# A change to a kernel

A Trainium2 kernel in raw Bass. Each change is traced through the code before it is run; then its result is given, and at the end why.

## The inputs

From the reference program:

~~~python
D_MODEL = 1024
BATCH = 1
SEQ = 256
DEPTH = 2
HEAD_DIM = 64
N_HEADS = D_MODEL // HEAD_DIM
D_FF = 4 * D_MODEL
DECAY_LORA = 64
AAA_LORA = 64
GATE_LORA = 160
N_SHIFT_MIX = 6
BLOCK_Q = 128
N_A_LAYERS = DEPTH // 2
N_B_LAYERS = DEPTH - N_A_LAYERS
NORM_EPS = 1e-6
GN_EPS = 64e-5
N_MIXERS = 2
NEG = -1e30
D_FF_2 = 4 * D_MODEL
RET_HEADS = 4
RET_DK = D_MODEL // RET_HEADS
RET_DV = 2 * RET_DK
RET_CHUNK = 128
RET_THETA = 10000.0
RET_IN = 2 * RET_HEADS * RET_DK + 2 * RET_HEADS * RET_DV
MOBA_HEADS = 8
MOBA_DH = D_MODEL // MOBA_HEADS
MOBA_BLOCK = 256
MOBA_TOPK = 3
MOBA_QCHUNK = 8
ROPE_THETA = 500000.0
ROPE_DIM = MOBA_DH // 4
MOBA_IN = 3 * MOBA_HEADS * MOBA_DH
_drawn_inputs = setup_inputs
def setup_inputs(seed=0):
    out = dict(first_inputs(seed))
    for name, value in second_inputs(seed + 1).items():
        if name != "x":
            out[name + "_2"] = value
    return out
def setup_inputs(seed=0):
    import zlib
    import numpy as np
    out = dict(_drawn_inputs(seed))
    spreads = {}
    factors = {'rwkv_w1': 8.0,
     'rwkv_w2': 8.0,
     'rwkv_a0': 2.977,
     'rwkv_a1': 3.052,
     'rwkv_a2': 3.171,
     'rwkv_k_k': 4.025,
     'rwkv_lnx_w': 2.787,
     'rwkv_lnx_b': 5.155,
     'kv_norm_g': 2.99,
     'k_norm_g': 5.84,
     'attn_norm_g': 5.918,
     'q_norm_g': 6.089,
     'ln_mlp_post_1_2': 2.787,
     'ln_mix_post_1_2': 2.904}
    for name, (base, spread) in spreads.items():
        noise = np.random.default_rng([zlib.crc32(name.encode()), seed]).standard_normal(out[name].shape)
        drawn = base * np.exp(spread * noise) if base else spread * noise
        out[name] = __import__('jax').numpy.asarray(drawn.astype(out[name].dtype))
    for name, factor in factors.items():
        out[name] = (out[name] * factor).astype(out[name].dtype)
    return out
~~~

## The kernel

This version passes the check below. Parts that the changes do not touch are left out, as marked.

~~~python
from contextlib import ExitStack
import numpy as np
import concourse.bass as bass
from concourse import mybir
F32 = mybir.dt.float32
F32R = mybir.dt.float32r
ACT = mybir.ActivationFunctionType
ALU = mybir.AluOpType
AXX = mybir.AxisListType.X
P = 128
D = 1024
T = 256
FF = 4096
MT = T // P
KT = D // P
RAW_RING, SPLIT_RING = 4, 2
UK, UN = 4, 512
NH = 16
# ... lines 19 to 25 left out
GEMMS = [("k", 8, 2), ("v", 8, 2), ("r", 8, 2), ("rwo", 8, 2), ("mlp0", 0, 0),
         ("fk", 8, 2), ("fq", 8, 2), ("fv", 8, 2), ("fo", 8, 2), ("mlp1", 0, 0),
         ("rq", 8, 2), ("rk", 8, 2), ("rv", 8, 4), ("rg", 8, 4), ("reo", 16, 2), ("mlp2", 0, 0),
         ("mq", 8, 2), ("mk", 8, 2), ("mv", 8, 2), ("mo", 8, 2), ("mlp3", 0, 0)]
READER = {"r": "act", "k": "act", "v": "act", "rwo": "sum", "fk": "act", "fv": "act", "fq": "act",
          "fo": "sum", "rq": "dve", "rk": "dve", "rv": "act", "rg": "act", "reo": "sum",
          "mq": "dve", "mk": "dve", "mv": "act", "mo": "sum"}
MLP_STEPS = FF // UN
MLP_UNITS = 4 * MLP_STEPS
def plan():
    u0, chunk0, u, g = {}, {}, 0, 0
    readers = []
    for name, kt, nn in GEMMS:
# ... lines 39 to 43 left out
        u += nn * kt // UK
# ... lines 45 to 50 left out
U0, CHUNK0, READ_COUNT, UNITS = plan()
VECS = ["rwkv_norm_g", "mu0", "mu1", "mu2", "mu3", "mu4", "mu5", "w0", "a0", "k_k", "k_a", "r_k",
        "kv_norm_g", "k_norm_g", "attn_norm_g", "q_norm_g", "mlp_norm_g0", "mlp_norm_g1",
        "ln_mix_pre_0", "ln_mlp_pre_0", "ln_mix_pre_1", "ln_mlp_pre_1"]
ROWS = ["lnx_w", "lnx_b", "ln_mix_post_0", "ln_mlp_post_0", "ln_mix_post_1", "ln_mlp_post_1"]
TURNS = [("rwkv", "rwkv_norm_g", 8, True, 0), ("rwo", None, 8, False, 0), ("mlp0", "mlp_norm_g0", 8, True, 0),
         ("kv", "kv_norm_g", 8, True, 0), ("attn", "attn_norm_g", 8, False, 1), ("fo", None, 8, False, 0),
         ("mlp1", "mlp_norm_g1", 8, True, 0), ("ret", "ln_mix_pre_0", 8, True, 0), ("reo", None, 16, False, 0),
# ... lines 59 to 63 left out
    for name, _, kt, norm, _ in TURNS:
# ... lines 65 to 72 left out
RESIDUALS = {"rwkv": 0, "mlp0": 4, "kv": 8, "mlp1": 12, "ret": 16, "mlp2": 20, "moba": 24, "mlp3": 28}
ROOTS = {"rwkv": 0, "kv": 1, "ret": 2, "moba": 3}
FEEDS = ("rwo", "mlp0", "kv", "attn", "mlp1", "ret", "mlp2", "moba", "mlp3")
def turn_bank(name, b):
    return (6, 7, 4, 5)[b] if name in FEEDS else 4 + b % 4
def constants():
# ... lines 79 to 94 left out
    c["head_spread"] = (i[:, None] == (32 * (h // 2 % 4) + 2 * (h // 8) + h % 2)[None, :]).astype(f)
# ... lines 96 to 118 left out
def build(nc, a, out):
    with ExitStack() as ctx:
# ... lines 121 to 125 left out
        raw = sb("raw", [P, RAW_RING, UK, UN])
        whi = sb("whi", [P, SPLIT_RING, UK, UN], F32R)
        wlo = sb("wlo", [P, SPLIT_RING, UK, UN], F32R)
# ... lines 129 to 200 left out
        ones, mids = at(24064, P), small[:, 104:120].unsqueeze(2)
        SPREAD = at(23040, KT, P)
        fK, fKP, fV, fQ = at(0, KT, T), at(8240, NH, T), at(12336, MT, D), at(14384, KT, T)
        fSQ, negc, frn = at(16432, KT, T), at(18480, T), at(18736, T)
        fQ2 = [fQ, fSQ]
# ... lines 206 to 253 left out
        beta_prod, beta_ready, turn_prod, ti_ready, tt_ready, corner_prod, corner_ready, p1_prod, p1_ready, \
            t12_prod, t12_ready, t22_ready = (sem(n) for n in (
                "beta_prod", "beta_ready", "turn_prod", "ti_ready", "tt_ready", "corner_prod",
# ... lines 257 to 275 left out
        def _(sp):
# ... lines 277 to 303 left out
            for name, kt, nn in GEMMS:
                if kt:
                    for i in range(nn * kt // UK):
# ... lines 307 to 323 left out
        def _(act):
# ... lines 325 to 330 left out
            def hi_upto(n):
                while done[0] < min(n, UNITS):
                    hi_unit(done[0])
                    done[0] += 1
# ... lines 335 to 357 left out
            def turn_hi(name, banks=None):
                i = TI[name]
                _, g, kt, _, half = TURNS[i]
                for b in banks or range(kt // 2):
# ... lines 362 to 365 left out
                    if g is None:
                        act.activation(XH[:, half * KT + 2 * b:half * KT + 2 * b + 2], src, ACT.Copy)\
                            .then_inc(turned_hi, 1)
                        continue
                    for j in range(2):
                        k = 2 * b + j
                        ins = act.activation(XH[:, half * KT + k], src[:, j], ACT.Copy, scale=gain(g, k))
                    ins.then_inc(turned_hi, 1)
            def read_chunk(name, n, put, ahead=False):
                g, kt = CHUNK0[name] + n, dict((q[0], q[1]) for q in GEMMS)[name]
                ue = U0[name] + (n + 1) * kt // UK
                hi_upto(ue + 1)
                act.wait_ge(unit_used, ue)
                if ahead:
                    hi_upto(ue + 2)
                for j in range(2):
                    put(n, j, psum[(g % 2) * 2 + j]).then_inc(acc_read["act"], 1)
# ... lines 383 to 385 left out
            def squared_and_scaled(dst, g):
                def put(n, j, b):
                    k = 4 * n + 2 * j
                    ins = act.activation(fSQ[:, k:k + 2], b[:, :].rearrange("p (a t) -> p a t", a=2), ACT.Square)
                    if n == 1 and j == 1:
                        ins.then_inc(sq_ready, 1)
                    for e in range(2):
                        ins = act.activation(dst[:, k + e], b[:, e * T:(e + 1) * T], ACT.Copy, scale=gain(g, k + e))
                    return ins
                return put
# ... lines 396 to 453 left out
            def head_squares(i, src):
                act.activation(KKSQ if i == 0 else fSQ, src, ACT.Square).then_inc(sq_ready, 1)
            def head_roots(i):
                act.wait_ge(sums_ms, i + 1)
                r = rn if i == 0 else frn
# ... lines 459 to 465 left out
                        for m in range(MT):
                            c0, c1 = (0, P) if m == 0 else (P, 3 * P)
                            ins = act.activation(E[:, h % 2, c0:c1], L[:, h % 2, c0:c1], ACT.Exp,
                                                 bias=att_nmax[:, h % 4, m:m + 1],
                                                 accum_out=att_sum[:, h % 16, m:m + 1])
                        ins.then_inc(expd, 1)
                    if h >= 1:
                        g = h - 1
                        act.wait_ge(e_turned, a0 + g + 1)
                        if g >= 2:
                            act.wait_ge(av_prod, a0 + g - 1)
                        act.activation(PT[:, g % 2], psum[2 + g % 2][:, 0:384], ACT.Copy).then_inc(pt_ready, 1)
# ... lines 478 to 496 stand in the diff
            hi_upto(3)
            read_chunk("k", 0, by_feature(kT))
            hi_upto(4)
            mix_to_hi(2, 1)
            read_chunk("k", 1, by_feature(kT))
            hi_upto(6)
            act.wait_ge(lora1, 2)
            for q, (dst, func) in enumerate(((tw, ACT.Tanh), (ta, ACT.Copy))):
                for e in range(2):
                    ins = act.activation(dst[e * LORA:(e + 1) * LORA, :], psum[4][q * LORA:(q + 1) * LORA, 0:T], func)
                ins.then_inc(lora1_act, 1)
            mix_to_hi(4, 0)
            read_chunk("v", 0, by_token_plain(V))
# ... lines 510 to 536 left out
            read_chunk("v", 1, by_token_plain(V))
# ... lines 538 to 544 left out
            read_chunk("r", 0, by_feature(rT))
# ... lines 546 to 559 left out
            def norm_root(r):
                act.wait_ge(gn_ms, r + 1)
                act.activation(gn_var, gn_var, ACT.Sqrt).then_inc(gn_sd, 1)
            def group_norm(r):
                norm_square(r)
                norm_root(r)
            for c in range(2):
                if c:
                    corner(1)
                else:
                    act.wait_ge(kappa_ready, 1)
                for i in range(5):
                    for f in range(2):
                        act.wait_ge(half_prod, 10 * c + 2 * i + f + 1)
                        act.activation(PM[c][:, f], psum[4 + f][:, :].rearrange("p (h s) -> p h s", h=KT), ACT.Copy)\
                            .then_inc(half_ready, 1)
                    if c == 0 and i == 3:
# ... lines 577 to 586 stand in the diff
                        .then_inc(p1_ready, 1)
                for f in range(2):
                    act.wait_ge(doubled, 10 * c + 8 + f + 1)
                    act.activation(PM[c][HD:P, f], TT_[HD:P, f], ACT.Copy).then_inc(t22_ready, 1)
                for f in range(2):
                    act.wait_ge(t12_prod, 2 * c + f + 1)
                    act.activation(PM[c][0:HD, f], psum[6 + f][0:HD, :].rearrange("p (h s) -> p h s", h=KT),
                                   ACT.Copy, scale=-1.0).then_inc(t12_ready, 1)
                if c == 0:
                    act.wait_ge(bonus_sum, 1)
                    act.activation(rn, psum[7][:, 0:T], ACT.Copy).then_inc(bonus_copied, 1)
                for g in range(4):
                    G_ = 4 * c + g
# ... lines 600 to 602 left out
                        act.wait_ge(bonus_turned, 1)
                        for q in range(2):
                            act.activation(
                                bonus[:, q * NH:(q + 1) * NH].rearrange("p (b j f) -> p j b f", b=2, j=4),
                                psum[7][:, T + q * P:T + (q + 1) * P].rearrange("p (j w) -> p j w", j=4)[:, :, 0:4]
                                .rearrange("p j (b f) -> p j b f", b=2), ACT.Copy).then_inc(bonus_read, 1)
                    if c == 0:
                        act.wait_ge(keys_turned, g + 1)
                        act.activation(KB, psum[6][:, :].rearrange("p (h s) -> p h s", h=4), ACT.Copy)\
                            .then_inc(keys_ready, 1)
                    if c and g == 3:
                        norm_root(2)
                    act.wait_ge(sa_prod, G_ + 1)
# ... lines 616 to 621 stand in the diff
                    group_norm(0)
            turn_hi("rwo", (0, 1))
            group_norm(3)
            hi_upto(U0["rwo"] + 3)
            turn_hi("rwo", (2, 3))
            hi_upto(U0["rwo"] + 4 + 1)
            turn_hi("mlp0", (0, 1))
            hi_upto(U0["rwo"] + 4 + 2)
            turn_hi("mlp0", (2, 3))
            mlp(0, "kv")
# ... lines 632 to 642 stand in the diff
            act.wait_ge(fox_in, 16 * 3)
            act.activation(WFH, wf.rearrange("p k n -> p (k n)"), ACT.Copy).then_inc(wf_hi, 1)
            hi_upto(U0["fq"] + 3)
            head_roots(1)
            act.wait_ge(sums_ready, 2)
            read_chunk("fq", 0, squared_and_scaled(fQ, "q_norm_g"), True)
            read_chunk("fq", 1, squared_and_scaled(fQ, "q_norm_g"), True)
            hi_upto(U0["fv"] + 3)
            head_roots(2)
            act.wait_ge(f_abs, 1)
            act.activation(fl[0:NH, :], fl[0:NH, :], ACT.Exp, scale=-1.0).then_inc(f_abs, 1)
            act.wait_ge(f_abs, 2)
            act.activation(fl[0:NH, :], fl[0:NH, :], ACT.Ln, bias=1.0).then_inc(f_ln, 1)
            act.wait_ge(rstd_done, NORM0[TI["kv"]] + 1)
            read_chunk("fv", 0, by_token(fV), True)
            fetch(ACT.Exp)
            read_chunk("fv", 1, by_token(fV))
            attention(0, NH, fL, fE, fPT, "fo")
            turn_hi("fo", (0, 1, 2))
            hi_upto(U0["fo"] + 2)
            turn_hi("fo", (3,))
            hi_upto(U0["fo"] + 4 + 1)
            turn_hi("mlp1", (0, 1))
            hi_upto(U0["fo"] + 4 + 2)
            turn_hi("mlp1", (2, 3))
            fetch(ACT.Sqrt)
            mlp(1, "ret")
            square("ret", 0)
            square("ret", 1)
            turn_hi("ret", (2, 3))
            square("ret", 2)
            square("ret", 3)
            root("ret")
            hi_upto(U0["rv"])
            act.wait_ge(rstd_done, NORM0[TI["ret"]] + 1)
            for n in range(4):
                read_chunk("rv", n, by_token(rV), True)
            for n in range(4):
                read_chunk("rg", n, by_token(rG, ACT.Silu), n < 3)
# ... lines 682 to 705 left out
            hi_upto(U0["mq"] + 2)
# ... lines 707 to 709 left out
            hi_upto(U0["mq"] + 3)
# ... lines 711 to 713 left out
            read_chunk("mv", 0, by_token(mV))
            fetch(ACT.Exp)
            read_chunk("mv", 1, by_token(mV))
# ... lines 717 to 728 left out
        def _(dve):
# ... lines 730 to 739 left out
            def lo_upto(n):
                while done[0] < min(n, UNITS):
                    lo_unit(done[0])
                    done[0] += 1
            def stats(name):
# ... lines 745 to 753 left out
                if name in ("mlp0", "mlp1"):
                    last = dve.reciprocal(norm_w, norm_v)
                elif name in ("mlp2", "mlp3"):
# ... lines 757 to 769 left out
            def turn_lo(name, banks=None):
                i = TI[name]
                _, g, kt, _, half = TURNS[i]
                for b in banks or range(kt // 2):
                    dve.wait_ge(turned_hi, SPLIT0[i] + b + 1)
                    src = bank_kt(turn_bank(name, b))
                    k = half * KT + 2 * b
                    if g is None:
# ... lines 778 to 784 left out
            def residual_chunks(name, after):
                for n in range(2):
                    g, kt = CHUNK0[name] + n, 8
                    ue = U0[name] + (3 + n if name == "rwo" else (n + 1) * kt // UK)
# ... lines 789 to 795 left out
            def mlp(i, after):
# ... lines 797 to 809 left out
                for j in range(MLP_STEPS):
# ... lines 811 to 817 left out
                    for f in range(UK):
# ... lines 819 to 859 left out
            def head_means(i, scale, eps):
                r, bank = (rn, 2) if i == 0 else (frn, 4)
                dve.wait_ge(sums_ready, i + 1)
                dve.tensor_scalar(r, psum[bank][:, 0:T], scale, eps, ALU.mult, ALU.add).then_inc(sums_ms, 1)
            def head_inverses(i):
                r = rn if i == 0 else frn
# ... lines 866 to 869 left out
            def head_sums(i, scale, eps):
                head_means(i, scale, eps)
                head_inverses(i)
# ... lines 873 to 918 left out
            def mix_to_lo(j, order, half):
                dve.wait_ge(mix_hi, j)
                s = slice(half * KT, (half + 1) * KT)
                dve.tensor_tensor(XL[:, s], XM[order % 2], XH[:, s].bitcast(F32), ALU.subtract).then_inc(mix_lo, 1)
            def first_to_lo(b):
                dve.wait_ge(first_hi, b + 1)
                s = slice(2 * b, 2 * b + 2)
                dve.tensor_tensor(XL[:, s], XM[0][:, s], XH[:, s].bitcast(F32), ALU.subtract).then_inc(first_lo, 1)
            for b in range(4):
                s = slice(2 * b, 2 * b + 2)
                dve.wait_ge(hT_ready, b + 1)
                dve.tensor_tensor(xxT[:, s, 1:T], hT[:, s, 0:T - 1], hT[:, s, 1:T], ALU.subtract)
                step(dve.tensor_scalar(xxT[:, s, 0:1], hT[:, s, 0:1], -1.0, None, ALU.mult))
# ... lines 932 to 940 stand in the diff
            dve.wait_ge(first_lo, 4)
            mix(2, 3)
            lo_upto(4)
            mix_to_lo(1, 2, 1)
            mix(3, 4)
            lo_upto(5)
            dve.wait_ge(mix_lo, 1)
            mix(4, 0)
            lo_upto(6)
            dve.wait_ge(lora1, 2)
            mix(5, 5)
            mix_to_lo(2, 4, 0)
# ... lines 953 to 969 left out
            step(dve.tensor_copy(mids, Lx[:, :, HD:HD + 1]))
            mid2 = mids.rearrange("p (k c) o -> p k (c o)", c=2)
            step(dve.tensor_tensor(state_scale, Lc[:, :, 0, P], mid2[:, :, 0], ALU.subtract))
            step(dve.tensor_tensor(state_scale, state_scale, mid2[:, :, 1], ALU.add))
            dve.tensor_tensor(Lx, Lx, mids.broadcast_to((P, 2 * KT, LW)), ALU.subtract).then_inc(centred, 1)
# ... lines 975 to 1003 left out
            def prepare(c):
# ... lines 1005 to 1007 left out
                for f in range(2):
                    dve.wait_ge(turn_prod, 2 * c + f + 1)
                    step(dve.tensor_tensor(TI_[:, f], bank8(6 + f), eight(0), ALU.mult))
                    dve.tensor_tensor(TI_[:, f], TI_[:, f], eight(1), ALU.add).then_inc(ti_ready, 1)
                for f in range(2):
                    dve.wait_ge(ti_ready, 2 * c + f + 1)
                    dve.transpose(TT_[:, f], TI_[:, f]).then_inc(tt_ready, 1)
            def level(c, i, work):
# ... lines 1016 to 1026 left out
                work(i)
# ... lines 1028 to 1045 left out
            def group_norm(r, part):
                y2 = Y[:, r // 2, (r % 2) * UN:(r % 2 + 1) * UN]
                y = y2.rearrange("p (h d) -> p h d", h=8)
                if part == 0:
                    dve.wait_ge(y_ready, 2 * r + 2)
                    step(dve.tensor_reduce(gn_mean, y, AXX, ALU.add))
                    step(dve.tensor_scalar(gn_mean, gn_mean, 1.0 / HD, None, ALU.mult))
                elif part == 1:
                    dve.tensor_tensor(y, y, gn_mean.unsqueeze(2).broadcast_to((P, 8, HD)), ALU.subtract)\
                        .then_inc(y_centred, 1)
                elif part == 2:
                    dve.wait_ge(y_squared, r + 1)
                    step(dve.tensor_reduce(gn_var, YQS[r].rearrange("p (h d) -> p h d", h=8), AXX, ALU.add))
                    dve.tensor_scalar(gn_var, gn_var, 1.0 / HD, GN_EPS, ALU.mult, ALU.add).then_inc(gn_ms, 1)
                elif part == 3:
                    dve.wait_ge(gn_sd, r + 1)
                    step(dve.reciprocal(gn_var, gn_var))
                    step(dve.tensor_tensor(y, y, gn_var.unsqueeze(2).broadcast_to((P, 8, HD)), ALU.mult))
                elif part == 4:
                    dve.wait_ge(gate_ready, r + 1)
                    step(dve.tensor_tensor(y2, y2, G[:, r // 2, (r % 2) * UN:(r % 2 + 1) * UN], ALU.mult))
                else:
                    v = W[:, (r % 2) * UN:(r % 2 + 1) * UN] if r >= 2 else V[:, 0, r * UN:(r + 1) * UN]
                    dve.tensor_tensor(y2, y2, v, ALU.add)\
                        .then_inc(y_done, 1)
            def first_work(i):
                for q in {0: (0,), 4: (1,)}.get(i, ()):
                    dve.wait_ge(acc_read["act"], READ_COUNT[CHUNK0["r"] + q][1])
                    s = slice(q * KT, (q + 1) * KT)
                    dve.tensor_tensor(AR[:, s, 1], r16[:, s], E1[:, s, 1:LW], ALU.mult).then_inc(rho_ready, 1)
                if i == 4:
                    dve.wait_ge(rho_ready, 2)
                    dve.wait_ge(kappa_ready, 1)
                    dve.wait_ge(lo_done, U0["rwo"])
                    for p in range(KT):
                        ins = dve.scalar_tensor_tensor(BONUS[:, p].rearrange("p (c t) -> p c t", c=2),
                                                       AR[:, 2 * p:2 * p + 2, 1], gain("r_k", p),
# ... lines 1083 to 1090 stand in the diff
            dve.wait_ge(kappa_ready, 1)
            for c in range(2):
                if c:
                    prepare(1)
                for i in range(5):
                    level(c, i, norm_work if c else first_work)
                for g in range(4):
                    pair_mask(c, g)
                    if c == 0 and g:
                        state(g - 1)
                        if g < 3:
                            lo_upto(U0["rwo"] + g)
# ... lines 1103 to 1122 stand in the diff
            residual_chunks("rwo", "mlp0")
            lo_upto(U0["mlp0"] + 2)
            turn_lo("mlp0", (2, 3))
            mlp(0, "kv")
            lo_upto(U0["fk"] + 3)
# ... lines 1128 to 1137 stand in the diff
            lo_upto(U0["fq"] + 4)
            def normed_keys(b):
                dve.wait_ge(rn_spread, 4 + b + 1)
                for f in range(2):
                    s = slice(f * HD, (f + 1) * HD)
                    ins = dve.tensor_tensor(fKP[s, 2 * b + f:NH:8], bank_kt(4 + b)[s], fK[s, b:KT:4], ALU.mult)
                ins.then_inc(spread_read, 1)
            def normed_queries(b):
                dve.wait_ge(rn_spread, 8 + b + 1)
                for f in (1, 0):
                    s = slice(f * HD, (f + 1) * HD)
                    ins = dve.tensor_tensor(fQ2[f][s, b:KT:4], bank_kt(4 + b)[s], fQ[s, b:KT:4], ALU.mult)
                ins.then_inc(spread_read, 1)
            dve.wait_ge(zeroed, 1)
            dve.wait_ge(acc_read["act"], READ_COUNT[CHUNK0["fk"] + 1][1])
            normed_keys(0)
            normed_keys(1)
            lo_upto(U0["fv"] + 1)
            normed_keys(2)
            normed_keys(3)
            lo_upto(U0["fv"] + 2)
# ... lines 1159 to 1168 left out
            lo_upto(U0["fv"] + 3)
# ... lines 1170 to 1175 left out
            lo_upto(U0["fv"] + 4)
            dve.wait_ge(acc_read["act"], READ_COUNT[CHUNK0["fq"] + 1][1])
            for b in range(4):
                normed_queries(b)
            lo_upto(U0["fo"] + 1)
            attention(0, NH, 1.0 / 8, fL, fCAUSAL, HD, fO, "fo")
            residual_chunks("fo", "mlp1")
            lo_upto(U0["mlp1"] + 2)
            turn_lo("mlp1", (2, 3))
            mlp(1, "ret")
            stats("ret")
            lo_upto(U0["rq"] + 3)
# ... lines 1188 to 1193 left out
            for i, (name, dst) in enumerate((("rq", rQ), ("rk", rK))):
# ... lines 1195 to 1249 left out
            lo_upto(U0["mq"] + 2)
            turn_lo("moba", (2, 3))
            lo_upto(U0["mq"] + 3)
            stats("moba")
            lo_upto(U0["mq"] + 4)
# ... lines 1255 to 1276 left out
            for i, (name, src, after) in enumerate((("mq", mQ, "mk"), ("mk", mK, "mv"))):
# ... lines 1278 to 1287 left out
            post_norm(2, U0["mo"] + 4, 0, 0)
            turn_lo("mlp3", (0, 1))
            lo_upto(U0["mlp3"] + 2)
            turn_lo("mlp3", (2, 3))
            mlp(3, None)
            post_norm(3, U0["mlp3"] + MLP_UNITS, 2, 1)
        @block.gpsimd
        def _(pool):
            pool.wait_ge(const_in, 16 * (len(CONST_KEEP) - 2))
            pool.wait_ge(sums_ready, 1)
            pool.dma_start(SPREAD0.rearrange("p k f -> p (k f)"), a["head_spread"]).then_inc(spread_in, 16)
            pool.wait_ge(prepared, 4)
            pool.wait_ge(exps_ready, 2)
# ... lines 1301 to 1306 stand in the diff
                        if i >= 2:
                            pool.wait_ge(half_prod, 10 * c + 2 * (i - 2) + f + 1)
                        pool.tensor_tensor(MBM[c][i % 2][:, f], MB[:, f], masks[:, 2 + i:3 + i].broadcast_to((P, KT, HD)),
                                           ALU.mult).then_inc(level_masked, 1)
            def gate(r):
                c, cols, n = r // 2, slice((r % 2) * UN, (r % 2 + 1) * UN), 3 * r
                v, gt = V[:, c, cols], G[:, c, cols]
                w = W[:, cols] if c else v
                bs = bonus[:, c * NH + (r % 2) * 8:c * NH + (r % 2) * 8 + 8]
                if c == 0:
                    pool.wait_ge(y_prod, 2 * r + 2)
                    pool.wait_ge(state_prod, 2 * r + 2)
                else:
# ... lines 1320 to 1347 left out
            pool.dma_start(SPREAD.rearrange("p k f -> p (k f)"), a["head_spread"]).then_inc(spread_in, 16)
# ... lines 1349 to 1371 left out
        def _(pe):
# ... lines 1373 to 1389 left out
            def feed(name, f):
                pe.wait_ge(residual, RESIDUALS[name] - 2 * (1 - f))
                turn(name, X, (2 * f, 2 * f + 1))
            def feed_by_rows(name):
# ... lines 1394 to 1397 left out
                            k = 2 * b + j
                            ins = pe.transpose(psum[turn_bank(name, b)][:, j * T + m * P:j * T + (m + 1) * P],
                                               X[:, m, k * P:(k + 1) * P], ident[:, :])
                        if m:
                            ins.then_inc(turned, 1)
                feed(name, 1)
            def spread_row(col, bank, c0, rows):
                for m in range(MT):
                    ins = pe.matmul(psum[bank][0:rows, c0 + m * P:c0 + (m + 1) * P],
                                    col[:, m:m + 1].broadcast_to((P, rows)), ident[:, :], start=(m == 0), stop=(m == 1))
                return ins
            def passes(out_, x, w, xs, ws, start, stop_=False):
                (xh, xl), (wh, wl) = x, w
# ... lines 1411 to 1433 stand in the diff
                        first, last = kt == 0, kt == kts - 1
                        x = half * KT + kt
                        if form == "token":
                            for m in range(MT):
                                ins = passes(psum[(g % 2) * 2 + m][:, :], (XH, XL), (whi, wlo),
                                             (slice(None), x, slice(m * P, (m + 1) * P)),
                                             (slice(None), s, k), first, last)
                        else:
                            for f in range(UK):
                                o = psum[(g % 2) * 2 + f // 2][:, (f % 2) * T:(f % 2 + 1) * T]
                                ins = passes(o, (whi, wlo), (XH, XL),
                                             (slice(None), s, k, slice(f * P, (f + 1) * P)),
                                             (slice(None), x), first and f % 2 == 0, last and f % 2 == 1)
                    if by_rows and kg == kts // UK - 1:
                        for m in range(MT):
                            for k in range(UK):
                                x = half * KT + kg * UK + k
                                ins = passes(psum[(g % 2) * 2 + m][:, :], (XH, XL), (whi, wlo),
                                             (slice(None), x, slice(m * P, (m + 1) * P)),
                                             (slice(None), s, k), False, k == UK - 1)
                            if m == 0:
                                ins.then_inc(half_done, 1)
                    ins.then_inc(unit_used, 1)
            def split_ready(name, fed=True):
                def ready(b):
                    if b == 1 and not fed:
                        feed(name, 1)
                    pe.wait_ge(turned_lo, SPLIT0[TI[name]] + b + 1)
                return ready
            def mlp(i, after):
                b, name, t0 = U0[f"mlp{i}"], f"mlp{i}", 4 * MLP_STEPS * i
                def up(u, j, kg):
                    pe.wait_ge(lo_done, u + 1)
                    for f in range(UK):
                        t = 4 * j + f
                        bank = psum[up_bank(t)]
                        if kg == 0 and t >= 4:
                            pe.wait_ge(up_sum, t0 + t - 3)
                        if t == 2 and kg == 0 and i < 2:
                            feed(name, 1)
                        for k2 in range(0, UK, 2):
                            kt = kg * UK + k2
# ... lines 1476 to 1484 left out
                        if kg and f < UK - 1:
                            ins.then_inc(up_done, 1)
                    ins.then_inc(unit_used, 1)
                def down(u, n, j):
# ... lines 1489 to 1492 left out
                    by_rows = end and n == 1 and after is None
                    for q in range(UK * MT):
                        k, m = (q % UK, q // UK) if by_rows else (q // MT, q % MT)
                        if end and n == 1 and after and q == UK:
                            feed(after, 0)
                        ins = passes(psum[2 + 2 * n + m][:, :], (XH, XL), (whi, wlo),
                                     (slice(None), KT + 4 * (j % 2) + k, slice(m * P, (m + 1) * P)),
                                     (slice(None), u % SPLIT_RING, k), j == 0 and k == 0, end and k == UK - 1)
                        if by_rows and q == UK - 1:
# ... lines 1502 to 1512 left out
            def head_sums(i, sq):
                pe.wait_ge(sq_ready, i + 1)
                for p in range(KT):
                    q, j = p // 4, p % 4
                    ins = pe.matmul(psum[4 if i else 2][32 * j:32 * j + 32, 0:T], keep["head_window"][:, 14 - 2 * q:46 - 2 * q],
                                    sq[:, p], start=(q == 0), stop=(q == 1 and i == 0))
                if i:
                    pe.wait_ge(rstd_done, NORM0[TI["kv"]] + 1)
                    for m in range(MT):
                        ins = pe.matmul(psum[4][:, m * P:(m + 1) * P], norm_w[:, m:m + 1].broadcast_to((P, P)),
                                        ident[:, :], start=False, stop=(m == 1))
                ins.then_inc(sums_ready, 1)
            def head_spread(i, r):
                pe.wait_ge(rn_ready, i + 1)
                pe.wait_ge(spread_in, 16 if i == 0 else 32)
                for p in range(KT):
                    q, j = p // 4, p % 4
                    rows = slice(32 * j, 32 * j + 32)
                    ins = pe.matmul(psum[4 + j][:, q * T:(q + 1) * T], (SPREAD if i else SPREAD0)[rows, p], r[rows],
                                    start=(q == 0), stop=(q == 1))
                    if q:
                        ins.then_inc(rn_spread, 1)
# ... lines 1535 to 1574 left out
            def att_ready(a0, name, O):
                def ready(b):
# ... lines 1577 to 1580 left out
                return ready
# ... lines 1582 to 1597 left out
            chunk("k", 0, "feature", 0, ready=lambda b: pe.wait_ge(first_lo, b + 1))
            pe.wait_ge(lora_in, 16 * 16)
            chunk("k", 1, "feature", 0)
            pe.wait_ge(mixed, 3)
            decay_and_rate()
            chunk("v", 0, "token", 1, ready=lambda b: pe.wait_ge(mix_lo, 1))
            def low_rank(q, w2, t1):
                for half in range(2):
                    if q == 0:
                        pe.wait_ge(lora1_act, 2)
                    else:
                        pe.wait_ge(lora2_read, 2 * half + 2)
                    for j in range(2):
                        for e in range(2):
                            b = 2 * half + e
# ... lines 1613 to 1622 left out
            head_sums(0, KKSQ)
            low_rank(1, a2s, ta)
            pe.wait_ge(sums_ms, 1)
            chunk("v", 1, "token", 1)
            def key_spread():
                pe.wait_ge(lora2_read, 8)
                head_spread(0, rn)
# ... lines 1630 to 1640 left out
            chunk("r", 0, "feature", 0, ready=lambda b: pe.wait_ge(mix_lo, 2), mids=((2, key_spread), (4, gates)))
# ... lines 1642 to 1673 left out
            def r_tiles():
                g = CHUNK0["r"] + 1
                pe.wait_ge(acc_read["act"], READ_COUNT[g - 2][1])
                for kt in range(KT):
                    u, k = U0["r"] + 2 + kt // UK, kt % UK
                    pe.wait_ge(lo_done, u + 1)
                    for f in range(UK):
# ... lines 1681 to 1684 left out
                    if k == UK - 1:
# ... lines 1686 to 1719 left out
            for c in range(2):
                if c:
                    prepare(1)
                for i in range(5):
                    for f in range(2):
                        n = 10 * c + 2 * i + f
                        if i == 0:
                            pe.wait_ge(ti_ready, 2 * c + f + 1)
# ... lines 1728 to 1846 left out
            for kg in range(2):
                for n in range(2):
                    g, u = CHUNK0["rwo"] + n, U0["rwo"] + 2 * kg + n
                    if kg == 0:
                        pe.wait_ge(acc_read["act"], READ_COUNT[g - 2][1])
                    pe.wait_ge(lo_done, u + 1)
                    for k in range(UK):
                        kt = kg * UK + k
                        if n == 0 and k % 2 == 0:
                            rwo_ready(kt // 2)
                        if n == 1 and kt == 7:
                            feed("mlp0", 0)
                        for m in range(MT):
                            ins = passes(psum[(g % 2) * 2 + m][:, :], (XH, XL), (whi, wlo),
                                         (slice(None), kt, slice(m * P, (m + 1) * P)), (slice(None), u % SPLIT_RING, k),
                                         kt == 0, kt == KT - 1)
                    ins.then_inc(unit_used, 1)
            mlp(0, "kv")
# ... lines 1865 to 1872 stand in the diff
                pe.wait_ge(fox_in, 16 * 3)
                pe.wait_ge(wf_lo, 1)
                for k in range(KT):
                    cols = slice(k * NH, (k + 1) * NH)
                    pe.matmul(psum[5][0:NH, :], WFH[:, cols], XHL[:, k].rearrange("p h t -> p (h t)"), start=(k == 0),
                              stop=False)
                    pe.matmul(psum[5][0:NH, 0:T], WFL[:, cols], XH[:, k], start=False, stop=(k == KT - 1))
                spread_row(norm_rstd, 6, 0, NH).then_inc(f_prod, 1)
# ... lines 1881 to 1899 stand in the diff
            for n in range(4):
                chunk("rv", n, "token")
            for n in range(3):
                chunk("rg", n, "token")
            def ret_scores(h):
                for m in range(MT):
                    o = psum[4 + h][:, 0:T] if m == 0 else psum[4 + h][:, T:T + P]
                    for e in range(2):
                        ins = pe.matmul(o, rK[:, h, e, m * P:(m + 1) * P], rQ[:, h, e, m * P:T],
                                        start=(m == 0 and e == 0), stop=(m == 1 and e == 1))
                ins.then_inc(scores, 1)
            def ret_values(h):
                pe.wait_ge(decayed, 2 if h == 0 else 4)
# ... lines 1913 to 1923 left out
            chunk("rg", 3, "token")
# ... lines 1925 to 1933 left out
            chunk("reo", 0, "token", kts=2 * KT, ready=reo_ready)
            chunk("reo", 1, "token", kts=2 * KT, by_rows=True)
            feed_by_rows("mlp2")
            mlp(2, None)
            feed_by_rows("moba")
            def rope_swap(i, name, src):
                pe.wait_ge(acc_read["dve"], READ_COUNT[CHUNK0[name] + 1][1])
                pe.wait_ge(moba_in, 16 * 4)
                for b in range(4):
                    if i:
                        pe.wait_ge(roped, b + 1)
                    for j in range(2):
                        ins = pe.matmul(psum[4 + b][0:ROPE, j * T:(j + 1) * T], mSWAP, src[:, 2 * b + j],
                                        start=(j == 0), stop=(j == 1))
                    ins.then_inc(rope_swapped, 1)
            chunk("mq", 0, "feature", ready=split_ready("moba"))
# ... lines 1950 to 1956 stand in the diff
            chunk("mv", 0, "token")
            rope_swap(1, "mk", mK)
            chunk("mv", 1, "token")
            pe.wait_ge(acc_read["act"], READ_COUNT[CHUNK0["mv"]][1])
            pe.wait_ge(roped, 8)
            attention(NH, MOBA_H, MOBA_D, lambda h: mQ[:, h], lambda h: mK[:, h], mE, mPT, mV, "mo", mO)
            chunk("mo", 0, "token", ready=att_ready(NH, "mo", mO))
            chunk("mo", 1, "token", by_rows=True)
            feed_by_rows("mlp3")
            mlp(3, None)
def pack(w):
    k, n = w.shape
    return w.reshape(k // 512, UK, P, n // UN, UN).transpose(3, 0, 2, 1, 4).reshape(-1, P, UK * UN)
# ... lines 1970 to 1978 left out
def laid_out(i):
    f = {k: np.asarray(v) for k, v in i.items()}
    o = {"x": f["x"].reshape(MT, P, D).transpose(1, 0, 2)}
    per = {"rwkv_norm_g": f["rwkv_norm_g"][0], "w0": f["rwkv_w0"][0], "a0": f["rwkv_a0"][0],
           "k_k": f["rwkv_k_k"][0], "k_a": f["rwkv_k_a"][0], "r_k": f["rwkv_r_k"][0],
           "kv_norm_g": f["kv_norm_g"], "k_norm_g": f["k_norm_g"], "attn_norm_g": f["attn_norm_g"][0],
# ... lines 1985 to 1998 left out
    ret, mo = f["w_in_0_2"], f["w_in_1_2"]
    w = {"r": f["rwkv_w_rkv"][0, 0], "k": f["rwkv_w_rkv"][0, 1], "v": f["rwkv_w_rkv"][0, 2],
         "rwo": f["rwkv_w_o"][0], "fk": f["kv_w"][:, :D], "fv": f["kv_w"][:, D:2 * D],
         "fq": f["attn_w_q"][0], "fo": f["attn_w_o"][0],
         "rq": ret[:, :D][:, cols], "rk": ret[:, D:2 * D][:, cols], "rv": ret[:, 2 * D:4 * D], "rg": ret[:, 4 * D:],
         "reo": f["w_out_0_2"], "mq": mo[:, :D], "mk": mo[:, D:2 * D], "mv": mo[:, 2 * D:], "mo": f["w_out_1_2"]}
# ... lines 2005 to 2021 left out
~~~

## The check

Each version is built for the chip and then run in the instruction-level simulator with its race detector on. The run must end, and the outputs must be finite and agree with the reference within bounds. A version can fail by a data race, a semaphore race, a deadlock, NaN or inf, wrong values, a read of memory that it has not written, or a refusal by the build. The simulator fills memory that was never written with NaN and refuses most reads of bytes that still belong to an earlier tile. The race detector takes semaphore waits and drains, with what follows from them, as order. Queue order serves between TensorE's matmuls and transposes, except in the row-tile case below; on another engine it does not order a compute instruction's write after an earlier compute instruction's read, whatever the distance. It also counts as data races, when nothing orders them, two engines on one PSUM bank and 32-partition quadrant, reads included; two matmuls from different row tiles of one tiling mode into one bank and quadrant; and two Pool instructions in which different Q7 cores both read or both write the same 16 partitions, the cores being counted from each operand's start partition. A wait on an engine's compute instruction covers its earlier compute instructions. Most reads of SBUF or PSUM bytes last written under another tensor's name are refused, padding included.

## Change 1, to the kernel above

~~~diff
--- before.py
+++ after.py
@@ -478,19 +478,23 @@
             act.wait_ge(vecs_in, 16)
             act.wait_ge(eps_ready, 1)
             norm_first()
-            for b in range(4):
-                if b == 1:
-                    hi_upto(1)
+            def first_turned(b):
                 act.wait_ge(turned, b + 1)
                 for j in range(2):
                     k = 2 * b + j
                     ins = act.activation(hT[:, k], bank_kt(4 + b)[:, j], ACT.Copy, scale=gain("rwkv_norm_g", k))
                 ins.then_inc(hT_ready, 1)
-            for b in range(4):
-                if b == 2:
-                    hi_upto(2)
+            def first_to_hi(b):
                 act.wait_ge(first_mixed, b + 1)
                 act.activation(XH[:, 2 * b:2 * b + 2], XM[0][:, 2 * b:2 * b + 2], ACT.Copy).then_inc(first_hi, 1)
+            first_turned(0)
+            hi_upto(1)
+            first_to_hi(0)
+            for b in range(1, 4):
+                first_turned(b)
+            hi_upto(2)
+            for b in range(1, 4):
+                first_to_hi(b)
             def mix_to_hi(order, half):
                 act.wait_ge(mixed, order)
                 act.activation(XH[:, half * KT:(half + 1) * KT], XM[order % 2], ACT.Copy).then_inc(mix_hi, 1)
@@ -577,10 +581,8 @@
                         read_chunk("r", 1, by_feature(rT))
                     if c == 0 and i == 4:
                         hi_upto(U0["rwo"] + 2)
-                    if c and i == 2:
+                    if c and i == 4:
                         norm_square(1)
-                    if c and i == 4:
-                        norm_root(1)
                 for f in range(2):
                     act.wait_ge(p1_prod, 2 * c + f + 1)
                     act.activation(X2[HD:P, f], psum[4 + f][HD:P, :].rearrange("p (h s) -> p h s", h=KT), ACT.Copy)\
@@ -616,6 +618,8 @@
                     act.activation(SA[g % 2], psum[4][:, 256:512], ACT.Copy).then_inc(sa_ready, 1)
                     act.wait_ge(y_prod, G_ + 1)
                     act.activation(Y[:, c, g * 256:(g + 1) * 256], psum[5][:, 0:256], ACT.Copy).then_inc(y_ready, 1)
+                    if c and g == 0:
+                        norm_root(1)
                     if c and g == 2:
                         norm_square(2)
                 if c == 0:
@@ -632,11 +636,10 @@
             turn_hi("kv", (2, 3))
             hi_upto(U0["fk"] + 3)
             turn_hi("attn")
-            read_chunk("fk", 0, squared_and_scaled(fK, "k_norm_g"))
-            hi_upto(U0["fk"] + 4)
+            read_chunk("fk", 0, squared_and_scaled(fK, "k_norm_g"), True)
+            hi_upto(U0["fk"] + 5)
             for q in range(4):
                 square("kv", q)
-            hi_upto(U0["fk"] + 5)
             fetch(ACT.Sqrt)
             root("kv")
             read_chunk("fk", 1, squared_and_scaled(fK, "k_norm_g"), True)
@@ -932,9 +935,11 @@
                 mix_tiles(0, 2, range(2 * b, 2 * b + 2)).then_inc(first_mixed, 1)
                 if b == 0:
                     lo_upto(1)
-                else:
-                    first_to_lo(b - 1)
-            lo_upto(2)
+                    first_to_lo(0)
+                if b == 2:
+                    first_to_lo(1)
+                    lo_upto(2)
+                    first_to_lo(2)
             first_to_lo(3)
             mix(1, 1)
             lo_upto(3)
@@ -1083,8 +1088,8 @@
                                                        k16[:, 2 * p:2 * p + 2], ALU.mult, ALU.mult)
                     ins.then_inc(bonus_prod, 1)
             def norm_work(i):
-                if i != 2:
-                    group_norm(1, min(i, 3) if i < 2 else i - 1)
+                for r, part in {0: ((0, 3),), 1: ((0, 4), (0, 5)), 2: ((1, 0),), 3: ((1, 1),)}.get(i, ()):
+                    group_norm(r, part)
             dve.wait_ge(prepared, 4)
             prepare(0)
             lo_upto(12)
@@ -1103,20 +1108,19 @@
                         else:
                             group_norm(0, 0)
                             group_norm(0, 1)
+                    elif g == 0:
+                        group_norm(1, 2)
                     elif g == 2:
-                        group_norm(1, 4)
-                        group_norm(1, 5)
+                        for part in range(3, 6):
+                            group_norm(1, part)
                     elif g == 3:
                         for part in range(6):
                             group_norm(2, part)
                 if c == 0:
                     state(3)
-                    for part in range(2, 6):
-                        group_norm(0, part)
-            for part in range(3):
-                group_norm(3, part)
+                    group_norm(0, 2)
             turn_lo("rwo", (0, 1))
-            for part in range(3, 6):
+            for part in range(6):
                 group_norm(3, part)
             lo_upto(U0["rwo"] + 3)
             turn_lo("rwo", (2, 3))
@@ -1128,10 +1132,9 @@
             turn_lo("attn")
             lo_upto(U0["fk"] + 5)
             stats("kv")
-            lo_upto(U0["fq"] + 1)
+            lo_upto(U0["fq"] + 2)
             dve.wait_ge(wf_hi, 1)
             dve.tensor_tensor(WFL, wf.rearrange("p k n -> p (k n)"), WFH.bitcast(F32), ALU.subtract).then_inc(wf_lo, 1)
-            lo_upto(U0["fq"] + 2)
             head_means(1, 1.0 / HD, 0.0)
             lo_upto(U0["fq"] + 3)
             head_inverses(1)
@@ -1301,6 +1304,7 @@
             pool.tensor_tensor(k16, k16, E2[:, :, 1:LW], ALU.mult).then_inc(kappa_ready, 1)
             def level_masks(c):
                 masks = keep["scan_masks"][:, :].rearrange("p (i s) -> p i s", s=HD)
+                pool.wait_ge(ti_ready, 2 * c + 2)
                 for i in range(1, 5):
                     for f in range(2):
                         pool.wait_ge(beta_ready, 2 * c + f + 1)
@@ -1411,23 +1415,24 @@
                 pe.matmul(out_, xh[xs], wh[ws], start=start, stop=False)
                 pe.matmul(out_, xh[xs], wl[ws], start=False, stop=False)
                 return pe.matmul(out_, xl[xs], wh[ws], start=False, stop=stop_)
-            def chunk(name, n, form, half=0, kts=KT, ready=None, mid=None, by_rows=False, mids=()):
+            def chunk(name, n, form, half=0, kts=KT, ready=None, by_rows=False, mids=()):
                 g = CHUNK0[name] + n
                 if g >= 2 and READ_COUNT[g - 2][0] != "sum":
                     who, c = READ_COUNT[g - 2]
                     pe.wait_ge(acc_read[who], c)
                 for kg in range(kts // UK):
                     u = U0[name] + n * (kts // UK) + kg
+                    for first_kt, work in mids:
+                        if first_kt == kg * UK:
+                            work()
                     pe.wait_ge(lo_done, u + 1)
                     s = u % SPLIT_RING
                     for k in range(UK):
                         kt = kg * UK + k
                         if ready is not None and n == 0 and kt % 2 == 0:
                             ready(kt // 2)
-                        if mid is not None and kt == mid[0]:
-                            mid[1]()
                         for first_kt, work in mids:
-                            if kt == first_kt:
+                            if kt == first_kt and k:
                                 work()
                         if by_rows and kg == kts // UK - 1:
                             break
@@ -1865,8 +1870,8 @@
             chunk("fk", 0, "feature", ready=split_ready("kv", False))
             chunk("fk", 1, "feature")
             chunk("fq", 0, "feature", 1, ready=lambda b: pe.wait_ge(turned_lo, SPLIT0[TI["fo"]]),
-                  mid=(4, lambda: head_sums(1, fSQ)))
-            chunk("fq", 1, "feature", 1, mid=(2, lambda: head_spread(1, frn)))
+                  mids=((4, lambda: head_sums(1, fSQ)),))
+            chunk("fq", 1, "feature", 1, mids=((2, lambda: head_spread(1, frn)),))
             def query_sums_and_forget():
                 pe.wait_ge(spread_read, 8)
                 head_sums(2, fSQ)
@@ -1881,19 +1886,19 @@
             def query_spread():
                 pe.wait_ge(f_z, 1)
                 head_spread(2, frn)
-            chunk("fv", 0, "token", mid=(4, query_sums_and_forget))
-            chunk("fv", 1, "token", mid=(1, query_spread))
+            chunk("fv", 0, "token", mids=((4, query_sums_and_forget),))
+            chunk("fv", 1, "token", mids=((1, query_spread),))
             pe.wait_ge(acc_read["act"], READ_COUNT[CHUNK0["fv"]][1])
             pe.wait_ge(spread_read, 12)
             pe.wait_ge(bias_in, 16 * 4)
             attention(0, NH, HD, lambda h: fQ2[h % 2][:, h // 2], lambda h: fKP[:, h], fE, fPT, fV, "fo", fO)
             chunk("fo", 0, "token", ready=att_ready(0, "fo", fO))
-            chunk("fo", 1, "token", mid=(6, lambda: feed("mlp1", 0)))
+            chunk("fo", 1, "token", mids=((6, lambda: feed("mlp1", 0)),))
             mlp(1, "ret")
             def ret_row():
                 pe.wait_ge(rstd_done, NORM0[TI["ret"]] + 1)
                 spread_row(norm_rstd, 6, 0, P).then_inc(row_ready, 1)
-            chunk("rq", 0, "feature", ready=split_ready("ret", False), mid=(6, ret_row))
+            chunk("rq", 0, "feature", ready=split_ready("ret", False), mids=((6, ret_row),))
             chunk("rq", 1, "feature")
             for n in range(2):
                 chunk("rk", n, "feature")
@@ -1950,7 +1955,7 @@
             def moba_row():
                 pe.wait_ge(rstd_done, NORM0[TI["moba"]] + 1)
                 spread_row(norm_rstd, 6, 0, P).then_inc(row_ready, 1)
-            chunk("mq", 1, "feature", mid=(2, moba_row))
+            chunk("mq", 1, "feature", mids=((2, moba_row),))
             chunk("mk", 0, "feature")
             rope_swap(0, "mq", mQ)
             chunk("mk", 1, "feature")
~~~

### Trace

1. The hunks in order.
 - ACT start: `first_turned` and `first_to_hi` are reordered. Touches hT, XM[0], XH, `hT_ready`, `first_hi`, banks 4 to 7.
 - ACT levels: `norm_square(1)` moves to c=1, i=4, and `norm_root(1)` leaves that place.
 - ACT pair loop: `norm_root(1)` is placed at c=1, g=0 after `y_ready`.
 - ACT fk: `ahead=True`, and `hi_upto(U0["fk"] + 5)` comes before the squares.
 - DVE start: `first_to_lo` and `lo_upto` are rearranged.
 - DVE `norm_work`: now a table of (r, part).
 - DVE pair loop: new `elif g == 0`; r=1 parts 3 to 5 at g=2; `group_norm(0, 2)` alone after c=0; r=3 parts all after `turn_lo("rwo", (0, 1))`.
 - DVE fq: the two `lo_upto` calls merge into one before WFL.
 - Pool `level_masks`: a new wait on `ti_ready`.
 - PE `chunk`: `mid` is folded into `mids`. Work at k=0 of a unit now runs before the `lo_done` wait. Callers are renamed.

2. Start of ACT and DVE: can the new interleaving lock? ACT does `first_turned(0)` (`hT_ready` 1), `hi_upto(1)`, then `first_to_hi(0)`, which waits `first_mixed` 1. DVE at b=0 waits `hT_ready` 1, mixes to `first_mixed` 1, does `lo_upto(1)`, then `first_to_lo(0)` waits `first_hi` 1, which ACT gives before it needs anything else. ACT then turns b=1..3 (`hT_ready` 4), does `hi_upto(2)`, and waits `first_mixed` 2. DVE at b=1 reaches `first_mixed` 2. At b=2 it reaches 3, waits `first_hi` 2 and 3, and both can be met. At b=3 it reaches 4, then `first_to_lo(3)`. XM[0] is next overwritten after `dve.wait_ge(first_lo, 4)`. The order is sound. Any other name for the XH bytes lies in lines left out.

3. PE `mids`: `(4, head_sums)` has 4 == kg*UK at kg=1, so it runs before `wait_ge(lo_done, u + 1)`. Inside the unit `and k` stops a second call, since k=0 there. `(6, ...)`, `(2, ...)` and `(1, ...)` have k=2, 2 and 1, and kg*UK is 0 or 4, so each runs once. `chunk("r", 0)` with `((2, key_spread), (4, gates))` runs once each as well. No work is doubled or lost.

4. Pool: `pool.wait_ge(ti_ready, 2 * c + 2)` asks for 2 and then 4. DVE `prepare(c)` increments `ti_ready` once per f, giving 2 for c=0 and 4 for c=1. Could gate(0) stand behind `level_masks(1)` and so lock DVE? The old DVE finished `group_norm(0, 4)`, which waits `gate_ready` 1, before `prepare(1)`. `level_masks(1)` at i=2..4 waits `half_prod` values from 11 up, products that need `prepare(1)`'s `ti_ready` 3. For the old version to end, gate(0) had to be ahead of `level_masks(1)`. The added wait does not move it.

5. ACT and DVE for r=1 in c=1, by hand. DVE i=0 does (0,3), i=1 does (0,4) and (0,5), i=2 does (1,0) with `y_ready` 4, and i=3 does (1,1), giving `y_centred` 2. ACT at i=4 calls `norm_square(1)`, the source of `y_squared` 2. DVE at c=1, g=0 does (1,2), which gives `gn_ms`. ACT after `y_ready` of g=0 calls `norm_root(1)`, which waits `gn_ms` 2 and gives `gn_sd` 2. DVE (1,3) at g=2 waits `gn_sd` 2. The intended chain is ordered for c=1.

6. The pair loop on DVE at c=0. The listing and the diff join at line 1103, and the indents give:
 `if c == 0 and g:` / `state(g - 1)` / `if g < 3:` / `lo_upto(...)` / `else:` (0,0),(0,1) / `elif g == 0:` / `group_norm(1, 2)` / `elif g == 2:` ...
 Is the new branch limited to c=1? For c=0, g=0 the test `c == 0 and g` is `True and 0`, which is false. Control goes to `elif g == 0`, which is true. So DVE calls `group_norm(1, 2)` in its first trip, c=0, g=0. The old code had only g == 2 and g == 3 as further branches, so c=0, g=0 fell through to nothing. For c=0, g=1..3 the first branch is taken.

7. What does that call wait for? Part 2 opens with `dve.wait_ge(y_squared, r + 1)`, that is 2. The squares come from ACT `norm_square`, whose body is left out. Its callers are `group_norm(0)` at the end of c=0, then `norm_square(1)` at c=1, i=4, and later r. For c=1, i=4 ACT must first pass `half_prod` 19 and 20, products of the c=1 levels, and PE reaches those only after `wait_ge(ti_ready, 3)`. `ti_ready` 3 is incremented by DVE `prepare(1)`, which stands after the blocked call on the same in-order queue.

8. Could `y_squared` reach 2 another way? The count needs two squares. ACT's c=0 groups are sequential, and DVE `state(0)` to `state(3)` all lie behind the blocked wait. Centred data for r=0 comes only from `group_norm(0, 1)` at c=0, g=3 on DVE, also behind it. Even if ACT squared r=0 early, the count would stop at 1. The second needs step 7's chain, which closes on DVE itself: DVE waits `y_squared` 2, ACT waits `half_prod` 19 and 20, PE waits `ti_ready` 3, DVE has not issued it. The Trainium skill describes VectorE's queue as strict FIFO, so no later DVE instruction can pass the wait. This is a cycle on every schedule.

9. Remaining places, briefly. fk: `hi_upto(U0["fk"] + 5)` needs the ring slot of unit +2, used by `chunk("fk", 1)`'s first unit, a matmul group that waits on no square. DVE reaches `lo_upto(U0["fk"] + 5)` before `stats("kv")`, so the lo halves come. The merged `lo_upto(U0["fq"] + 2)` before `wf_lo` only delays WFL; PE needs it in `query_sums_and_forget` at fv. r=3 parts 0 to 2 behind `turn_lo("rwo", (0, 1))`: ACT also does `turn_hi("rwo", (0, 1))` before `group_norm(3)`, so the orders agree.

10. Weighing. The start reordering, `mids` and the Pool wait hold on the printed lines. The new `elif g == 0` fires in c=0 as well, where DVE would wait for a count that only work behind it can produce. It is met on every schedule, before any output is stored, and before a wrong `gn_var` could matter. The forecast is a hang.

Verdict before the run: it deadlocks (chance of passing: 3 in 100).

### Result

The version deadlocked.

~~~text
DeadlockException: Deadlock detected!
simulate(): machine quiescent with 19 timeline(s) still parked — deadlock:
  core 0 I-103: parked on SemWait { wait: SyncWait { sync_type: semaphore, id: 204, ant_name: Some("y_prod"), wait_mode: sem_ge_imm, wait_value: Some(8), wait_reg: None }, receive_overhead_ns: 0 }
  core 0 I-2853: parked on SemWait { wait: SyncWait { sync_type: semaphore, id: 213, ant_name: Some("y_squared"), wait_mode: sem_ge_imm, wait_value: Some(2), wait_reg: None }, receive_overhead_ns: 7 }
  core 0 I-5020: parked on SemWait { wait: SyncWait { sync_type: semaphore, id: 204, ant_name: Some("y_prod"), wait_mode: sem_ge_imm, wait_value: Some(2), wait_reg: None }, receive_overhead_ns: 8 }
  core 0 I-6298: parked on SemWait { wait: SyncWait { sync_type: semaphore, id: 177, ant_name: Some("pair_masked"), wait_mode: sem_ge_imm, wait_value: Some(8), wait_reg: None }, receive_overhead_ns: 12 }
  core 0 I-714: parked on SemWait { wait: SyncWait { sync_type: semaphore, id: 200, ant_name: Some("rhs_prod"), wait_mode: sem_ge_imm, wait_value: Some(2), wait_reg: None }, receive_overhead_ns: 8 }
[cut]
~~~

## Trying a fix

Steps 6 to 8 found this. I-2853, parked on `y_squared` 2, is `group_norm(1, 2)` called at c=0, g=0; the other printed waits fit its stall, though the list is cut. The branch `elif g == 0` must require `c`. The g == 2 and g == 3 branches cannot run at c=0.

~~~diff
--- before.py
+++ after.py
@@ -1109,5 +1109,5 @@
                             group_norm(0, 0)
                             group_norm(0, 1)
-                    elif g == 0:
+                    elif c and g == 0:
                         group_norm(1, 2)
                     elif g == 2:
~~~

At c=0, g=0 VectorE now falls through as before the change. At c=1, g=0 the squares of ScalarE's i=4 supply `y_squared` 2, then `gn_ms` 2 and `gn_sd` 2 follow in order. The risk is a race or a wait in the later group-norm parts or in the fk hunks, which the deadlock could have hidden. The printed counts all close, so a pass is likely. Chance of passing: 86 in 100.

The patched version passed the check.

The pass confirms that `elif c and g == 0:` removes the deadlock and shows no second fault behind it in the simulator; the patched version was not run on a chip. It cures the fault, adds no wait and gives up no part of the change. The forecast's source for `y_squared` 2 is a guess in part, since the body of `norm_square` is left out. The other hunks were not tested alone.

## Why change 1 failed

The deciding rule is that of an in-order queue: a wait cannot be met by work that stands behind it on its own queue, nor by work of another engine that needs such work first. The Trainium skill's page "TensorE: Matmul & The Clock Gate" gives VectorE a strict FIFO queue, so a chip would hang too (not run). Before the change the chain had, after its first test, only the branches for g of 2 and 3, and neither test holds at c=0, g=0, so that pair fell through.

The trace in hindsight. The forecast was right. Step 6 decided it, by evaluating `c == 0 and g` at c=0, g=0, and steps 7 and 8 closed the cycle; these deciding steps hold. Step 7 took `norm_square` as the source of `y_squared` although its body is left out, and step 4 inferred the place of gate(0) from the old version finishing. The patched version keeps the start reordering, the `mids` change and the Pool wait, so the simulator found no fault in what steps 2 to 4 judged sound.

To carry over. When a branch is added to an `if`/`elif` chain whose first test joins two conditions, evaluate the chain for every loop pair, including the one that used to fall through, and check that each wait reached there can be met without any work that stands behind it on its own queue, directly or through another engine.
